# A change to a kernel

A Trainium2 kernel in raw Bass. Each change is traced through the code before it is run; then its result is given, and at the end why.

## The inputs

From the reference program:

~~~python
D_MODEL = 1024
BATCH = 1
SEQ = 128
DEPTH = 2
DEC_BATCH = 1
DEC_SEQ = 512
PAST_LEN = 128
GRID_W = 64
CHUNK = 128
N_MIXERS = 2
N_A = (DEPTH + 1) // 2
N_B = DEPTH // 2
A_HEADS = 4
A_DV = D_MODEL // A_HEADS
A_DK = A_DV // 2
A_IN = 2 * A_HEADS * A_DK + 2 * A_HEADS * A_DV + 4 * A_HEADS
A_FBIAS_LO = 3.0
A_FBIAS_HI = 6.0
B_HEADS = 8
B_DK = D_MODEL // B_HEADS
B_DV = 2 * D_MODEL // B_HEADS
B_IN = 2 * B_HEADS * B_DK + 2 * B_HEADS * B_DV
B_DECAY_BASE = 5.0
ROPE_BASE = 10000.0
D_FF = ((8 * D_MODEL // 3 + 127) // 128) * 128
CONV_W = 3
EPS = 1e-6
kernel_name = 'hybrid_mlstm_retention_diffusion_step'
F32 = jnp.float32
_drawn_inputs = setup_inputs
def setup_inputs(seed: int = 0) -> dict:
    key = jax.random.key(seed)
    ks = jax.random.split(key, 32)
    nrm = lambda k, shape, s: jax.random.normal(k, shape, F32) * s
    f_bias = jnp.linspace(A_FBIAS_LO, A_FBIAS_HI, A_HEADS, dtype=F32)
    b_gate = nrm(ks[10], (N_A, 4, A_HEADS), 0.1)
    b_gate = b_gate.at[:, 1].add(f_bias).at[:, 3].add(f_bias)
    decay = B_DECAY_BASE + jnp.arange(B_HEADS, dtype=F32) + nrm(ks[14], (N_B, 2, B_HEADS), 0.1)
    return {
        'x_prompt': nrm(ks[0], (BATCH, SEQ, D_MODEL), 1.0),
        'x_sample': nrm(ks[1], (DEC_BATCH, DEC_SEQ, D_MODEL), 1.0),
        'state_mlstm_C': nrm(ks[2], (DEC_BATCH, N_A, 2, A_HEADS, A_DK, A_DV), 0.5),
        'state_mlstm_n': nrm(ks[3], (DEC_BATCH, N_A, 2, A_HEADS, A_DK), 0.5),
        'state_mlstm_m': nrm(ks[4], (DEC_BATCH, N_A, 2, A_HEADS), 1.0),
        'state_ret_S': nrm(ks[5], (DEC_BATCH, N_B, 2, B_HEADS, B_DK, B_DV), 1.0),
        'c': nrm(ks[6], (DEC_BATCH, D_MODEL), 1.0),
        'c_ctx': nrm(ks[7], (D_MODEL,), 1.0),
        'norm_gain': 1.0 + nrm(ks[8], (DEPTH, 4, D_MODEL), 0.02),
        'ada_w': nrm(ks[9], (DEPTH, D_MODEL, 6 * D_MODEL), 0.5 * D_MODEL ** -0.5),
        'ada_b': nrm(ks[11], (DEPTH, 6 * D_MODEL), 0.1),
        'ml_w_in': nrm(ks[12], (N_A, D_MODEL, A_IN), D_MODEL ** -0.5),
        'ml_b_gate': b_gate,
        'ml_norm': 1.0 + nrm(ks[13], (N_A, A_HEADS, A_DV), 0.02),
        'ml_w_out': nrm(ks[15], (N_A, A_HEADS * A_DV, D_MODEL), (A_HEADS * A_DV) ** -0.5),
        'ret_w_in': nrm(ks[16], (N_B, D_MODEL, B_IN), D_MODEL ** -0.5),
        'ret_decay': decay,
        'ret_norm': 1.0 + nrm(ks[17], (N_B, B_HEADS, B_DV), 0.02),
        'ret_w_out': nrm(ks[18], (N_B, B_HEADS * B_DV, D_MODEL), (B_HEADS * B_DV) ** -0.5),
        'ffn_w_up': nrm(ks[19], (DEPTH, D_MODEL, 2 * D_FF), D_MODEL ** -0.5),
        'ffn_conv': nrm(ks[20], (DEPTH, CONV_W, 2 * D_FF), 0.5),
        'ffn_conv_b': nrm(ks[21], (DEPTH, 2 * D_FF), 0.02),
        'ffn_w_down': nrm(ks[22], (DEPTH, D_FF, D_MODEL), D_FF ** -0.5),
    }
def setup_inputs(seed=0):
    import zlib
    import numpy as np
    out = dict(_drawn_inputs(seed))
    spreads = {}
    factors = {'ml_norm': 7.803, 'ret_norm': 8.0, 'ffn_conv_b': 4.188}
    for name, (base, spread) in spreads.items():
        noise = np.random.default_rng([zlib.crc32(name.encode()), seed]).standard_normal(out[name].shape)
        drawn = base * np.exp(spread * noise) if base else spread * noise
        out[name] = __import__('jax').numpy.asarray(drawn.astype(out[name].dtype))
    for name, factor in factors.items():
        out[name] = (out[name] * factor).astype(out[name].dtype)
    return out
~~~

## The kernel

This version passes the check below. Parts that the changes do not touch are left out, as marked.

~~~python
from contextlib import ExitStack, contextmanager
import math
import numpy as np
import concourse.bass as bass
from concourse import mybir
F32 = mybir.dt.float32
F32R = mybir.dt.float32r
ACT = mybir.ActivationFunctionType
ALU = mybir.AluOpType
ds = bass.ds
P = 128
D_MODEL = 1024
# ... lines 13 to 15 left out
TOK = PROMPT + SAMPLE
# ... lines 17 to 59 left out
def hybrid_step(nc, x_prompt, x_sample, st_C, st_n, st_m, st_S, c_lat, c_ctx, norm_gain, ada_w, ada_b,
# ... lines 61 to 63 left out
    with ExitStack() as ctx:
        def sb(name, shape, stack=ctx, dt=F32):
            return stack.enter_context(nc.sbuf_tensor(name, shape, dt))
        def sem(name):
            return ctx.enter_context(nc.semaphore(name))
# ... lines 69 to 90 left out
        ident, mean_w, ones, add_rows = (common[:, 0:P], common[:, P:2 * P], common[:, 2 * P:3 * P],
# ... lines 92 to 157 left out
        for s in range(2):
            with ExitStack() as place:
                turn.append(sb(f"turn{s}", [P, UNIT], place))
            turn_low.append(sb(f"turn_low{s}", [P, UNIT], turn_mem, F32R))
# ... lines 162 to 180 left out
        PJ = ctx.enter_context(nc.psum_tensor("PJ", [P, 2, 2, 512], F32))
        AT = ctx.enter_context(nc.psum_tensor("AT", [P, 4, 512], F32))
        ATf = AT[:, :, :].rearrange("p b n -> p (b n)")
        def chunks(bank):
            return ATf[:, bank * 512:bank * 512 + TOK].rearrange("p (c l) -> p c l", l=P)
        mean_half = [AT[:, 2 + b, 0:HALF] for b in range(2)]
        rstd = ATf[:, 1024:1024 + TOK]
        lead_more = [AT[:, m::2, 0:HALF] for m in range(2)]
        ada_sums = AT[:, 1, :]
        ada_cols = AT[:, 0, :].rearrange("p (t j r) -> p j t r", t=4, j=4)
# ... lines 191 to 212 left out
        scaled_ready, u_ready, y_scaled, x_added = sem("scaled_ready"), sem("u_ready"), sem("y_scaled"), sem("x_added")
# ... lines 214 to 263 left out
        out_bank = [AT[:, 0, :], AT[:, 1, :], PJ[:, 0, 0, :], PJ[:, 0, 1, :], PJ[:, 1, 0, :], PJ[:, 1, 1, :], AT[:, 2, :],
                    AT[:, 3, :], AT[:, 0, :], AT[:, 1, :]]
        block = ctx.enter_context(nc.Block())
        @block.sync
        def _(sp):
            uses = [Tally() for _ in range(SLOTS)]
# ... lines 270 to 445 left out
        def _(pool):
# ... lines 447 to 562 left out
        def _(a):
# ... lines 564 to 566 left out
            outs = [Tally() for _ in range(SLOTS)]
            landed = [Tally() for _ in range(SLOTS)]
# ... lines 569 to 619 left out
            def y_half(gap, n, m, b, s):
                square_y(gap, n, PJ[:, s, b, 0:HALF])
                a.activation(uT[:, m, b * HALF:(b + 1) * HALF], PJ[:, s, b, 0:HALF], ACT.Copy).then_inc(pj_free[s], 1)
# ... lines 623 to 657 left out
            def start_row_out(c):
# ... lines 659 to 661 left out
                a.activation(ada_mem[:, c % 4, :], AT[:, c % 2, 0:2 * P], ACT.Copy).then_inc(
# ... lines 663 to 709 left out
            def gate_rows():
                a.wait_ge(ml_in, 16 * 10)
                banks = AT[:, 2:4, 0:HALF]
# ... lines 713 to 723 left out
            for layer in range(DEPTH):
# ... lines 725 to 735 left out
                def evac_qkv(first=False, after=None, led=False):
                    if first:
                        a.wait_ge(turned, turnn.add())
                    for t in range(4):
# ... lines 740 to 743 left out
                        else:
                            s = pj(t // 2)
                            a.activation(out, PJ[:, s, :, 0:HALF], ACT.Copy, scale=1.0 if t < 2 else DK ** -0.5
# ... lines 747 to 759 left out
                    for t in range(2 * CH):
                        s = pj(2 + t // CH)
                        a.activation(vt[:, t % CH, t // CH, 0:DV], PJ[:, s, 0, 0:DV], ACT.Copy).then_inc(pj_free[s], 1)
# ... lines 763 to 770 left out
                def evac_gate(t):
# ... lines 772 to 775 left out
                    a.activation(gt[:, t, :].rearrange("p (b t) -> p b t", b=2), PJ[:, s, :, 0:HALF],
# ... lines 777 to 781 left out
                if layer == 0:
                    for g in range(GROUPS[0]):
                        evac_qkv(g == 0)
                        if g == 0:
                            a.wait_ge(rowT_full, 1)
                            a.activation(eqcol[:, :, :].rearrange("p c r -> p (c r)"), AT[:, 3, 0:CH * 64], ACT.Exp
# ... lines 788 to 871 left out
                if layer == 0:
# ... lines 873 to 876 left out
                    for m in range(OUT0_FULL):
                        s = pj(0)
                        for b in range(2):
                            square_y(0, 2 * m + b, PJ[:, s, b, 0:HALF])
                        a.activation(uT[:, m, :].rearrange("p (b t) -> p b t", b=2), PJ[:, s, :, 0:HALF], ACT.Copy
# ... lines 882 to 920 left out
                def up_pair(t, tile, s_in, led=False):
                    for b in range(2):
# ... lines 923 to 928 left out
                        a.activation(conv[:, b, :].rearrange("p (b t) -> p b t", b=2),
                                     lead_more[b] if led else PJ[:, s, :, 0:HALF],
# ... lines 931 to 987 left out
        def _(v):
# ... lines 989 to 991 left out
            outs = [Tally() for _ in range(SLOTS)]
# ... lines 993 to 1005 left out
            def first_rstd():
                v.wait_ge(std_ready, stn.add())
                link(v.reciprocal(tok_rstd[:, :], tok_rstd[:, :]))
                v.tensor_tensor(diag[:, :, :], ident.unsqueeze(1).to_broadcast([P, CH, P]),
                                tok_rstd[:, :].unsqueeze(2).to_broadcast([P, CH, P]), ALU.mult).then_inc(diag_ready, 1)
                v.wait_ge(rstd_full, 1)
# ... lines 1012 to 1086 left out
            def start_modulate(c):
# ... lines 1088 to 1091 left out
                out = AT[:, c % 2, 2 * P + 4 * c:2 * P + 4 * c + 4]
# ... lines 1093 to 1119 left out
            v.memset(AT[:, 0:2, 0:2 * P], 0.0).then_inc(sums_zero, 1)
            s = pj_turned()
            v.tensor_copy(cols[:, :], PJ[:, s, :, :].rearrange("p b n -> p (b n)")[:, 0:COLS]).then_inc(pj_free[s], 1)
            for c in range(CH):
                s = pj_turned()
                v.tensor_copy(xT[:, :, c * P:(c + 1) * P], PJ[:, s, :, :].rearrange("p b (k t) -> p (b k) t", t=P)
                              ).then_inc(pj_free[s], 1)
            for layer in range(DEPTH):
                if layer == 0:
                    first_rstd()
# ... lines 1130 to 1182 left out
                    v.tensor_copy(bcol[:, :, :].rearrange("p c r -> p (c r)"), AT[:, 2, 0:CH * 64]).then_inc(bcol_ready, 1)
# ... lines 1184 to 1205 left out
                def ret_diagonal():
                    v.wait_ge(ret_exp, 3)
                    link(v.tensor_tensor(Dm[:, :, :], Dm[:, :, :], ident.unsqueeze(1).to_broadcast([P, B_HEADS, P]), ALU.add))
# ... lines 1209 to 1235 left out
                if layer == 0:
                    for h in range(A_HEADS):
# ... lines 1238 to 1280 left out
                        for d in range(2):
                            v.wait_ge(ds_full, 2 * h + d + 1)
                            ins = v.tensor_copy(Cout[:, d, :], AT[:, 0, 0:DV + 1])
                            if d == 1:
                                ins.then_inc(out_staged, 1)
                            for n in range(1, 4):
                                c = n if d == 0 else CH - n
                                ins = (v.scalar_tensor_tensor(Cst[:, d, n, :], Cst[:, d, n - 1, :],
                                                            wsdec[:, d, 1, c:c + 1], AT[:, n, 0:DV + 1],
# ... lines 1290 to 1295 left out
                        for c in range(CH):
                            b = 2 * (c % 2)
                            v.wait_ge(o_full, CH * h + c + 1)
                            den = AT[:, b:b + 2, DV]
# ... lines 1300 to 1302 left out
                            link(v.tensor_scalar(hn[:, c, :], AT[:, b, 0:DV], dn[:, 0:1], None, ALU.mult))
                            v.scalar_tensor_tensor(hn[:, c, :], AT[:, b + 1, 0:DV], dn[:, 1:2], hn[:, c, :],
# ... lines 1305 to 1310 left out
                else:
                    scnt, dcnt, ocnt, gcount, swn = (Tally() for _ in range(5))
# ... lines 1313 to 1427 left out
                def taps(t, b, led=False):
                    if led:
                        src, done = lead_more[b], lead_taps
                    else:
                        s = pjn.n % 2
                        pjn.add()
                        src, done = PJ[:, s, :, 0:HALF], pj_free[s]
# ... lines 1435 to 1458 left out
                def down_tile(m, slot):
                    s = pj(slot)
                    v.tensor_copy(uT[:, ds(m, 1), :].rearrange("p a (b t) -> p (a b) t", b=2), PJ[:, s, :, 0:HALF]
# ... lines 1462 to 1465 left out
                for kind, turns, first in FFN:
# ... lines 1467 to 1477 left out
                    else:
# ... lines 1479 to 1484 left out
                        else:
                            gap = 2 * layer + 1
                            for t in range(DOWN_HALF):
# ... lines 1488 to 1490 left out
                                v.tensor_tensor(y, PJ[:, s, b, 0:HALF], y, ALU.add).then_inc(pj_free[s], 1)
# ... lines 1492 to 1505 left out
        def _(pe):
            full = [Tally() for _ in range(SLOTS)]
            pjn, free = Tally(), [Tally(), Tally()]
            hrn, splits = Tally(), [Tally(), Tally()]
            scn, stc, qzn, hnn, ron = (Tally() for _ in range(5))
# ... lines 1511 to 1515 left out
            def pj_slot():
                s = pjn.n % 2
                pjn.add()
                pe.wait_ge(pj_free[s], free[s].now())
                free[s].add()
                return s
            def first_rstd():
                pe.wait_ge(diag_ready, 1)
                d = diag[:, :, :].rearrange("p c t -> p (c t)")
                pe.matmul(rstd[:, 0:512], ones, d[:, 0:512], start=True, stop=True)
                pe.matmul(rstd[:, 512:TOK], ones, d[:, 512:TOK], start=True, stop=True).then_inc(rstd_full, 1)
# ... lines 1527 to 1546 left out
            s = pj_slot()
            for n in range(5):
                ins = pe.transpose(PJ[:, s, n // 4, (n % 4) * P:(n % 4 + 1) * P], rows[:, n, :], ident)
# ... lines 1550 to 1552 left out
            def start_step(c):
# ... lines 1554 to 1556 left out
                for odd in range(2):
                    for j in range(4):
                        k = 2 * j + odd
                        w = 32 if k == 0 else 2
                        ins = pe.matmul(AT[32 * j:32 * j + w, c % 2, 0:2 * P], silu(k), rows_at[:, k, :, :],
                                        start=(odd == 0), stop=(odd == 1))
                ins.then_inc(start_made, 1)
            def start_turn(c):
                if c < KT - 1:
                    pe.wait_ge(start_row, c + 1)
                else:
                    pe.wait_ge(ada_row, 1)
                for b in range(2):
                    at = 2 * P + 4 * c + 2 * b
                    ins = pe.matmul(AT[:, c % 2, at:at + 2], ada_mem[:, c % 4, b * P:(b + 1) * P], add_rows, start=True, stop=True)
                ins.then_inc(start_turned if c < KT - 1 else ada_done, 1)
            def ada_out(j, k):
                return ada_sums[32 * j:32 * j + (32 if k == 0 else 2), :]
            def ada_step(part, k, slot, rows_at):
                unit(slot)
                for j in range(4):
                    ins = pe.matmul(ada_out(j, k), silu(k), rows_at[:, j * 512:(j + 1) * 512],
                                    start=(k == 0), stop=(k == KT - 1))
                ins.then_inc(made[slot], 1)
            def early_step(n, part, k):
                if k == 0:
                    pe.wait_ge(ada_row, part)
                pe.wait_ge(early_full[n % 2], 16 * (n // 2 + 1))
                rows_at = early[:, n % 2, :] if n < 2 * KT else h_units[:, n % 2, :] if n < TURN_N else turn[n % 2]
                for j in range(4):
                    ins = pe.matmul(ada_out(j, k), silu(k), rows_at[:, j * 512:(j + 1) * 512],
                                    start=(k == 0), stop=(k == KT - 1))
                ins.then_inc(early_made[n % 2], 1)
            def ada_turn(part):
                pe.wait_ge(ada_row, part + 1)
                pe.wait_ge(mod_ready, part)
                for t in range(4):
                    ins = pe.transpose(AT[:, 0, t * P:(t + 1) * P], ada_rows[:, t * P:(t + 1) * P], ident)
                ins.then_inc(ada_done, 1)
            def project_split(weights_high, weights_low, kts, at, step, high, low, s, source_ready=None):
                for k in range(kts):
                    if source_ready:
                        split, before = source_ready
                        pe.wait_ge(split, before + k + 1)
                    for n, (w, x) in enumerate(((weights_high, high), (weights_high, low), (weights_low, high))):
                        for b in range(2):
                            ins = pe.matmul(PJ[:, s, b, 0:HALF], w[:, at + k * step:at + k * step + P],
                                            x[:, k, b * HALF:(b + 1) * HALF],
                                            start=(k == 0 and n == 0), stop=(k == kts - 1 and n == 2))
                return ins
            def half_tile(weights_high, weights_low, kts, at, step, high, low, s, b, before=None, ks=None):
                for k in ks or range(kts):
                    if before:
                        before(k)
                    for n, (w, x) in enumerate(((weights_high, high), (weights_high, low), (weights_low, high))):
                        ins = pe.matmul(PJ[:, s, b, 0:HALF], w[:, at + k * step:at + k * step + P],
                                        x[:, k, b * HALF:(b + 1) * HALF],
                                        start=(k == 0 and n == 0), stop=(k == kts - 1 and n == 2))
                return ins
            def lead_tile(b, m, ks, out, high, low, ats, step):
                for k in ks:
                    at = ats[m] + k * step
                    for n, (w, x) in enumerate(((high, u_high), (high, u_low), (low, u_high))):
                        ins = pe.matmul(out, w[:, at:at + P], x[:, k, b * HALF:(b + 1) * HALF],
                                        start=(k == 0 and n == 0), stop=(k == KT - 1 and n == 2))
                return ins
            def lead_pair(gap, weights_high, weights_low, ats, step, slot, beside, between=None, more=None):
                slots = [pj_slot(), pj_slot()]
                for k in range(KT):
                    pe.wait_ge(ul_ready, u_count(gap, 0, k))
                    for m in range(2):
                        lead_tile(0, m, (k,), PJ[:, slots[m], 0, 0:HALF], weights_high, weights_low, ats, step)
                    if k == 0:
                        y_stat_last(gap)
                for k in range(KT):
                    x_stat_second(gap, k)
                    if beside:
                        beside(k)
                if between:
                    between()
                if more:
                    pe.wait_ge(l_split[1], splits[1].add())
                    for m in range(2):
                        lead_tile(0, m, range(KT), lead_more[m][:, 0, :], w_high[1], more, ats, step)
                for k in range(KT):
                    pe.wait_ge(ul_ready, u_count(gap, 1, k))
                    for m in range(2):
                        ins = lead_tile(1, m, (k,), PJ[:, slots[m], 1, 0:HALF], weights_high, weights_low, ats, step)
                        if k == KT - 1:
                            ins.then_inc(made[slot], 1)
# ... lines 1647 to 1652 stand in the diff
                for k in range(KT):
                    ins = pe.transpose(PJ[:, s, k // 4, (k % 4) * P:(k % 4 + 1) * P], xin[:, c, k * P:(k + 1) * P], ident)
                ins.then_inc(turned, 1)
            pe.wait_ge(silu_ready, 2)
            start_slots = []
            pe.wait_ge(sums_zero, 1)
            def start_tiles(c):
                if c == 0:
                    full[0].add()
                    pe.wait_ge(l_split[0], splits[0].add())
                    start_slots.extend((pj_slot(), pj_slot()))
                pe.wait_ge(ul_ready, c + 1)
                for m, s in enumerate(start_slots):
                    at = c * 256 + m * P
                    for n, (w, x) in enumerate(((w_high[0], u_high), (w_high[0], u_low), (ring_low[0], u_high))):
                        for b in range(2):
                            ins = pe.matmul(PJ[:, s, b, 0:HALF], w[:, at:at + P], x[:, c, b * HALF:(b + 1) * HALF],
# ... lines 1670 to 1682 stand in the diff
                def gate_products():
                    pe.wait_ge(ml_in, 16 * 10)
                    for k in range(KT):
                        pe.wait_ge(u_ready, k + 1)
                        for b in range(2):
                            ins = pe.matmul(AT[:, 2 + b, 0:HALF], wg[:, k, :, :].rearrange("p b r -> p (b r)"),
                                            uT[:, k, b * HALF:(b + 1) * HALF], start=(k == 0), stop=(k == KT - 1))
                    ins.then_inc(turned, 1)
                def turn_gate_rows():
                    pe.wait_ge(rowb_ready, 1)
                    for n, row in enumerate((ri, rf)):
                        for c in range(CH):
                            ins = pe.transpose(AT[:, 2 + n, c * 64:(c + 1) * 64], row[:, c * P:(c + 1) * P], ident[0:64, 0:64])
                    ins.then_inc(rowT_full, 1)
                    pe.wait_ge(bcol_ready, 2)
                def split_unit(slot):
                    full[slot].add()
                    pe.wait_ge(l_split[slot % 2], splits[slot % 2].add())
                def project_unit(slot, m, source_ready=None):
                    s = pj_slot()
                    project_split(w_high[slot % 2], ring_low[slot], KT, m * P, 256, u_high, u_low, s,
                                  source_ready).then_inc(made[slot], 1)
                def project_piece(s, m, ks):
                    for k in ks:
                        for n, (w, x) in enumerate(((w_high[0], u_high), (w_high[0], u_low), (ring_low[0], u_high))):
                            for b in range(2):
                                ins = pe.matmul(PJ[:, s, b, 0:HALF], w[:, k * 256 + m * P:k * 256 + (m + 1) * P],
                                                x[:, k, b * HALF:(b + 1) * HALF],
                                                start=(k == 0 and n == 0), stop=(k == KT - 1 and n == 2))
                    if ks[-1] == KT - 1:
                        ins.then_inc(made[0], 1)
                def gate(t):
                    if t % 2 == 0:
                        split_unit(t // 2)
                    project_unit(t // 2, t % 2)
                def q_tile(m, source_ready=None):
                    if m == 0:
                        split_unit(0)
                    project_unit(0, m, source_ready)
                def kv(after=None, led=False):
                    if not led:
                        split_unit(1)
                        for m in range(2):
                            project_unit(1, m)
                            if after:
                                after(2 + m)
                    for hh in range(2):
                        split_unit(2 + hh)
                        for c in range(CH):
                            s = pj_slot()
                            for k in range(KT):
                                for n, (x, w) in enumerate(((u_high, w_high[hh]), (u_high, ring_low[2 + hh]),
                                                            (u_low, w_high[hh]))):
                                    ins = pe.matmul(PJ[:, s, 0, 0:DV], x[:, k, c * P:(c + 1) * P],
                                                    w[:, k * DV:(k + 1) * DV], start=(k == 0 and n == 0),
                                                    stop=(k == KT - 1 and n == 2))
                            ins.then_inc(made[2 + hh], 1)
                            if after:
                                after(4 + hh * CH + c)
                def scores(hh):
                    for c in range(CH):
                        pe.matmul(chunks(0)[:, c, :], qk[:, 2 + hh, c * P:(c + 1) * P], qk[:, hh, c * P:(c + 1) * P],
                                  start=True, stop=True)
                    for c in range(CH):
                        ins = pe.transpose(chunks(2)[:, c, :], qk[:, 2 + hh, c * P:(c + 1) * P], ident)
                    ins.then_inc(score_full, 1)
                def turn_back():
                    pe.wait_ge(hn_ready, hnn.add())
                    for vh in range(2):
                        for c in range(CH):
                            ins = pe.transpose(chunks(2 * vh)[:, c, :], hn[:, c, vh * P:(vh + 1) * P], ident)
                    ins.then_inc(ht_full, 1)
                out_slots = {}
                def out_ahead(*products):
                    for m, ks in products:
                        if m not in out_slots:
                            if m == 0:
                                unit(0)
                            out_slots[m] = pj_slot()
                        s = out_slots[m]
                        for k in ks:
                            for b in range(2):
                                ins = pe.matmul(PJ[:, s, b, 0:HALF], ring[0][:, (2 * k + m) * P:(2 * k + m + 1) * P],
# ... lines 1766 to 1768 left out
                def out_ahead_split(*products):
                    for m, ks in products:
                        if m not in out_slots:
                            split_unit(2 + m)
                            out_slots[m] = pj_slot()
                        for k in ks:
                            pe.wait_ge(htl_ready, KT + k + 1)
                            for n, (w, x) in enumerate(((w_high[m], h_both), (w_high[m], hT_low), (ring_low[2 + m], h_both))):
                                ins = pe.matmul(PJ[:, out_slots[m], 0, 0:HALF], w[:, k * P:(k + 1) * P], x[:, k, 0:HALF],
# ... lines 1778 to 1784 left out
                if layer == 0:
# ... lines 1786 to 1788 left out
                    for g in range(GROUPS[0]):
# ... lines 1790 to 1797 left out
                        for hh in range(2):
# ... lines 1799 to 1812 left out
                            if in_pieces:
                                if hh == 1:
                                    split_unit(0)
                                piece_slot = pj_slot()
# ... lines 1817 to 1822 left out
                            for d in range(2):
# ... lines 1824 to 1828 left out
                                for n in range(4):
                                    c = n if d == 0 or n == 0 else CH - n
                                    ins = pe.matmul(AT[:, n, 0:DV + 1], kz[d][:, c, :], vt[:, c, hh, :], start=True, stop=True)
# ... lines 1832 to 1838 left out
                            for c in range(CH):
                                if c >= 2:
                                    pe.wait_ge(o_free, CH * h + c - 1)
                                for d in range(2):
                                    o = AT[:, 2 * (c % 2) + d, 0:DV + 1]
# ... lines 1844 to 1909 left out
                if layer == 0:
# ... lines 1911 to 1921 left out
                    for t in range(2 * OUT0_HALF):
# ... lines 1923 to 1937 left out
                        half_tile(OUT0_HIGH[j], ring_low[j], KT, (m % 2) * P, 2 * P, h_both[:, 0:KT, :], h_both[:, KT:, :],
                                  pj_slot(), b, before).then_inc(made[j], 1)
# ... lines 1940 to 1950 left out
                else:
                    out_ahead_split((0, range(10, 2 * KT)), (1, range(10, 2 * KT)))
                    early_step(TURN_N, P_TURN, 0)
                    for u in range(2, 2 * KT):
# ... lines 1955 to 1972 left out
                        half_tile(w_high[j], low, 2 * KT, 0, P, h_both, hT_low, pj_slot(), b, before
# ... lines 1974 to 1978 left out
                for kind, turns, first in FFN:
                    out_per = 2 if kind == "up" else 1
                    def ffn_unit(j, source_ready=None):
                        pe.wait_ge(l_split[j], splits[j].add())
                        for b in range(out_per):
                            s = pj_slot()
# ... lines 1985 to 1989 left out
                    if kind == "down" and first > 0:
                        gap = 2 * layer + 1
                        first_slots = []
                        for ks in (range(HALVES[1] - 1), range(HALVES[1] - 1, HALVES[1])):
                            for t in range(2):
                                if ks[0] == 0:
                                    pe.wait_ge(l_split[t], splits[t].add())
                                    first_slots.append(pj_slot())
# ... lines 1998 to 2001 left out
                        for t in range(2, DOWN_HALF):
# ... lines 2003 to 2013 left out
                            half_tile(w_high[j], w_low[j], HALVES[1], 0, P, act_high, act_low, pj_slot(), b, before
# ... lines 2015 to 2031 left out
            def out_turn(n, k):
                c = OUT_ORDER[n][0]
                ins = pe.transpose(out_bank[n][:, (k % 4) * P:(k % 4 + 1) * P], xT[:, k, c * P:(c + 1) * P], ident)
# ... lines 2035 to 2057 left out
def shape_constants():
    one = np.arange(P)
    common = np.concatenate([np.eye(P), np.full((P, P), 1.0 / D_MODEL), np.ones((P, P)),
# ... lines 2061 to 2086 left out
def kernel(**inputs):
# ... lines 2088 to 2092 left out
    for name, a in {**given, **{"k_" + n: a for n, a in shape_constants().items()}}.items():
        arrays[f"in_{name}"] = a
        args.append(nc.dram_tensor(f"in_{name}", a.shape, mybir.dt.from_np(a.dtype), kind="ExternalInput").ap())
    for i, shape in enumerate(_OUTS):
        args.append(nc.dram_tensor(f"out_{i}", shape, F32, kind="ExternalOutput").ap())
    args.append(nc.dram_tensor("x_saved_dram", (P, KT, TOK), F32, kind="Internal").ap())
# ... lines 2099 to 2101 left out
~~~

## The check

Each version is built for the chip and then run in the instruction-level simulator with its race detector on. The run must end, and the outputs must be finite and agree with the reference within bounds. A version can fail by a data race, a semaphore race, a deadlock, NaN or inf, wrong values, a read of memory that it has not written, or a refusal by the build. The simulator fills memory that was never written with NaN and refuses most reads of bytes that still belong to an earlier tile.

## Change 1, to the kernel above

~~~diff
--- before.py
+++ after.py
@@ -1647,6 +1647,9 @@
                 if more:
                     for m in range(2):
                         lead_tile(1, m, range(KT), lead_more[m][:, 1, :], w_high[1], more, ats, step).then_inc(made[1], 1)
+            def keep_busy(n):
+                for _ in range(n):
+                    pe.matmul(AT[:, 3, 2 * P:3 * P], ident, ones, start=True, stop=True)
             for c in range(CH):
                 pe.wait_ge(x_in[c], 16)
                 s = pj_slot()
@@ -1670,13 +1673,15 @@
                                             start=(c == 0 and n == 0), stop=(c == KT - 1 and n == 2))
                     if c == KT - 1:
                         ins.then_inc(made[0], 1)
+            keep_busy(10)
+            first_rstd()
             for c in range(KT):
                 start_step(c)
-                if c == 0:
-                    first_rstd()
                 if c >= 2:
                     start_tiles(c - 2)
                 start_turn(c)
+                if c < 2:
+                    keep_busy((13, 6)[c])
             start_tiles(KT - 2)
             start_tiles(KT - 1)
             for layer in range(DEPTH):
~~~

### Trace

1. The hunks, in order.
- Hunk 1 defines `keep_busy(n)`: n TensorE matmuls of `ident` by `ones` into `AT[:, 3, 2 * P:3 * P]`, `start=True, stop=True`. It has no wait and no increment.
- Hunk 2 calls `keep_busy(10)` and `first_rstd()` before the `start_step` loop, removes `first_rstd()` from after `start_step(0)`, and calls `keep_busy(13)` after `start_turn(0)` and `keep_busy(6)` after `start_turn(1)`. This touches `diag_ready`, `rstd_full`, and banks 2 and 3 of `AT`.

2. Operand legality. `ident` is `common[:, 0:P]` and `ones` is `common[:, 2 * P:3 * P]`. Both are 128 by 128 F32 in SBUF, and the output is 128 columns, 512 bytes at byte 1024 of a 2 KiB bank. It stays within one bank, and TensorE may write PSUM.

3. Are `ident` and `ones` written before `keep_busy(10)`? PE has already run `pe.transpose(..., rows[:, n, :], ident)` and the `xin` transposes, so `ident` has been awaited. `ones` is another slice of the same `common`. The load is left out, so whether one DMA brings both cannot be read here; the shared array built by `np.concatenate` makes that likely.

4. Does the early `first_rstd()` hang? PE now waits `diag_ready` before `start_step(0)`. VectorE increments it in its own `first_rstd`, after the `sums_zero` memset, the `cols` copy and five `xT` copies, which need only earlier PE transposes. Before that VectorE waits `std_ready`. ScalarE would close a cycle only if it ran `start_row_out(0)`, which needs `start_made`, before producing `std_ready`. That order is in left-out lines. No cycle follows from the printed ones.

5. Which bytes hold `rstd`? TOK is 128 + 512 = 640. `rstd = ATf[:, 1024:1024 + TOK]` covers flat columns 1024 to 1663: all of bank 2, and columns 0 to 127 of bank 3. The second matmul, `rstd[:, 512:TOK]`, fills those 128. `keep_busy` writes columns 256 to 383 of bank 3, so the bytes are disjoint while the bank is the same.

6. Does the fill destroy anything through `has_written`? Each `start=True` clears bits of bank 3, not data. Both `rstd` matmuls are single complete groups, so no accumulation is lost. `gate_products` later restarts bank 3 with `start=(k == 0)`. Values survive.

7. `keep_busy(10)` itself: its writes precede the `rstd` matmul on the same engine, and matmuls complete in program order. VectorE reads only after `v.wait_ge(rstd_full, 1)`, carried by the later matmul, so these ten are ordered before that read. The one printed VectorE touch of `AT` before then is the memset of banks 0 and 1.

8. Can `keep_busy(13)` meet VectorE's use of `rstd`? After `rstd_full` reaches 1, VectorE's remaining work is left out, but that wait exists for consuming `rstd`, which includes bank 3. Meanwhile PE runs `start_step(0)` into bank 0, then `start_turn(0)` waits `start_row` 1. ScalarE gives that after copying `AT[:, 0, 0:2 * P]`, a path from PE to ScalarE and back with no VectorE step printed in it. Then thirteen matmuls write bank 3.

9. Is there a later PE wait on VectorE that closes this? `start_tiles(0)` waits `ul_ready` 1, but it runs at c = 2. `start_turn(1)` waits only `start_row` 2 before `keep_busy(6)`. `start_step` has left-out lines, so a wait there is not excluded; none printed orders the `rstd` reads first. Before the change PE touched only banks 0 and 1 and `PJ` in this stretch, leaving bank 3 alone until `gate_products`, which waits `u_ready`.

10. Does disjointness save it? The Trainium skill's PSUM page says a TensorE write and a VectorE read in one bank and quadrant collide even on disjoint columns, and that guarding must go by bank. Both accesses span all 128 partitions, so all four quadrants meet.

11. The loop's remaining trips, c = 2 to 7, add nothing. The riskiest point is the thirteen writes to bank 3 against VectorE's reads of `rstd`, with no printed wait between them. A hang through `std_ready` and a completed pass, should a left-out wait keep the two apart, are less likely. The forecast is a PSUM bank conflict in bank 3.

Verdict before the run: it fails with a data race (chance of passing: 39 in 100).

### Result

The version failed with a data race.

~~~text
PsumBankConflict: PSUM bank conflict (core 0): PE WRITE(AT) and the earlier DVE READ(AT) both use PSUM bank 7, partitions 0-31, and nothing orders them: the earlier instruction is DVE instruction #13 and engine PE is only synchronized with DVE instructions through #10.
Prior Instruction I-3098 : DVE TensorTensor out=[dt.float32@x_norm_set+5760:[[10240, 128], [1, 640]]] in=[dt.float32@xT_set+640:[[5120, 128], [1, 640]], dt.float32@AT_set+1024:[[2048, 128], [1, 640]]] op=AluOpType.mult  update:S[scaled_ready]++1
Current Instruction I-5734 :  PE Matmult out=[dt.float32@AT_set+1792:[[2048, 128], [1, 128]]] in=[dt.float32@common_set+256:[[386, 128], [1, 128]], dt.float32@common_set:[[386, 128], [1, 128]]] start_tensor_calc=True stop_tensor_calc=True tile_size=(128, 128) tile_position=(0, 0) 
~~~

## Trying a fix

Steps 8 to 10 found this: bank 7 is `AT` bank 3 behind the four `PJ` banks, DVE #13 reads `rstd` for k = 1, and `keep_busy((13, 6)[c])` writes there with PE ordered only through #10. Those fills need a bank whose readers precede `diag_ready`: `PJ`.

~~~diff
--- before.py
+++ after.py
@@ -1648,7 +1648,7 @@
                     for m in range(2):
                         lead_tile(1, m, range(KT), lead_more[m][:, 1, :], w_high[1], more, ats, step).then_inc(made[1], 1)
-            def keep_busy(n):
+            def keep_busy(n, out):
                 for _ in range(n):
-                    pe.matmul(AT[:, 3, 2 * P:3 * P], ident, ones, start=True, stop=True)
+                    pe.matmul(out, ident, ones, start=True, stop=True)
             for c in range(CH):
                 pe.wait_ge(x_in[c], 16)
@@ -1674,5 +1674,5 @@
                     if c == KT - 1:
                         ins.then_inc(made[0], 1)
-            keep_busy(10)
+            keep_busy(10, AT[:, 3, 2 * P:3 * P])
             first_rstd()
             for c in range(KT):
@@ -1682,5 +1682,5 @@
                 start_turn(c)
                 if c < 2:
-                    keep_busy((13, 6)[c])
+                    keep_busy((13, 6)[c], PJ[:, 0, 0, 0:P])
             start_tiles(KT - 2)
             start_tiles(KT - 1)
~~~

VectorE copies every early `PJ` tile before it raises `diag_ready`, which PE awaits in `first_rstd`, so the later fills meet no reader. `start_tiles(0)` takes its `PJ` slots after both fills and restarts its sums. The ten earlier fills stay in `AT` bank 3, ahead of `rstd_full`. No semaphore count changes. The remaining risk is a left-out reader of `PJ` on ScalarE or a second fault behind this one; a pass is likely. Chance of passing: 89 in 100.

The patched version passed the check.

The run confirms that the later fills meet no conflict in `PJ`; the patched version was not run on a chip. The patch cures the fault and gives up nothing: all 29 fills and the early `first_rstd()` stay. The 19 later fills use `PJ` without `pj_slot()`, so their order rests on `diag_ready` rising after the `PJ` copies.

## Why change 1 failed

The Trainium skill's PSUM page gives the rule: order goes by bank and quadrant, not by address. By that page a TensorE write that meets a VectorE read there raises `PSUM_COLLISION` and mostly corrupts the read, so a chip could give wrong results if the two met in time. Before the change, the first printed PE write to bank 3 after `first_rstd()` was in `gate_products`, behind `u_ready`.

The trace in hindsight. The forecast was right, and steps 8 to 10 decided it. Steps 8 and 9 rested partly on left-out lines: the VectorE code after `rstd_full` and the gap in `start_step`. The message settles both, with a read of all 640 columns that PE had not been ordered after. Step 4's doubt about `std_ready` is settled too: that read follows `first_rstd`, so the early wait did not hang. Step 3's doubt about `ones` is not named by the message, but the patched version still uses both operands and passes.

To carry over. When TensorE writes to PSUM are added or moved, dummy matmuls included, check every other engine's pending accesses to the same bank in the quadrants they write, not only to the same columns, and find the wait that orders them.
